# A change to a kernel

A Trainium2 kernel in Tile for eight cores. Each change is traced through the code before it is run; then its result is given, and at the end why.

## The inputs

From the reference program:

~~~python
D_MODEL = 1024
BATCH = 1
SEQ = 1024
DEPTH = 1
HEAD_DIM = 64
N_FOX_HEADS = 8
N_SB_HEADS = 8
FOX_WIDTH = N_FOX_HEADS * HEAD_DIM
SB_WIDTH = N_SB_HEADS * HEAD_DIM
MIX_WIDTH = FOX_WIDTH + SB_WIDTH
IN_COLS = 3 * FOX_WIDTH + 3 * SB_WIDTH + N_FOX_HEADS
Q_BLOCK = 128
N_MEM = 256
N_MEM_HEADS = 4
MEM_HEAD_DIM = D_MODEL // N_MEM_HEADS
D_FF = ((8 * D_MODEL // 3 + 255) // 256) * 256
CONV_WIDTH = 3
EPS = 1e-6
kernel_name = "hybrid_fox_stickbreak_memxattn_convffn"
_drawn_inputs = setup_float32
def setup_float32(seed: int = 0) -> dict:
    key = jax.random.key(0)
    ks = jax.random.split(key, 24)
    f32 = jnp.float32
    def nrm(k, shape, fan_in):
        return jax.random.normal(k, shape, f32) * (fan_in ** -0.5)
    def gain(k, shape):
        return 1.0 + 0.02 * jax.random.normal(k, shape, f32)
    return {
        "x": jax.random.normal(ks[0], (BATCH, SEQ, D_MODEL), f32),
        "mem": jax.random.normal(ks[1], (BATCH, N_MEM, D_MODEL), f32),
        "attn_norm_g": gain(ks[2], (DEPTH, D_MODEL)),
        "w_in": nrm(ks[3], (DEPTH, D_MODEL, IN_COLS), D_MODEL),
        "b_forget": jnp.linspace(1.0, 6.0, N_FOX_HEADS, dtype=f32)[None, :]
                    + 0.1 * jax.random.normal(ks[4], (DEPTH, N_FOX_HEADS), f32),
        "fox_out_g": gain(ks[5], (DEPTH, FOX_WIDTH)),
        "sb_out_g": gain(ks[6], (DEPTH, SB_WIDTH)),
        "w_out": nrm(ks[7], (DEPTH, MIX_WIDTH, D_MODEL), MIX_WIDTH),
        "xattn_norm_g": gain(ks[8], (DEPTH, D_MODEL)),
        "mem_norm_g": gain(ks[9], (DEPTH, D_MODEL)),
        "w_mq": nrm(ks[10], (DEPTH, D_MODEL, D_MODEL), D_MODEL),
        "w_mkv": nrm(ks[11], (DEPTH, D_MODEL, 2 * D_MODEL), D_MODEL),
        "w_mo": nrm(ks[12], (DEPTH, D_MODEL, D_MODEL), D_MODEL),
        "ffn_norm_g": gain(ks[13], (DEPTH, D_MODEL)),
        "w_up": nrm(ks[14], (DEPTH, D_MODEL, 2 * D_FF), D_MODEL),
        "conv_w": nrm(ks[15], (DEPTH, CONV_WIDTH, 2 * D_FF), CONV_WIDTH),
        "conv_b": 0.02 * jax.random.normal(ks[16], (DEPTH, 2 * D_FF), f32),
        "w_down": nrm(ks[17], (DEPTH, D_FF, D_MODEL), D_FF),
        "final_norm_g": gain(ks[18], (D_MODEL,)),
    }
def setup_float32(seed=0):
    import zlib
    import numpy as np
    out = dict(_drawn_inputs(seed))
    spreads = {}
    factors = {'attn_norm_g': 2.669,
     'fox_out_g': 5.226,
     'sb_out_g': 5.088,
     'xattn_norm_g': 8.0,
     'mem_norm_g': 8.0,
     'ffn_norm_g': 4.772,
     'conv_b': 4.984,
     'final_norm_g': 2.903}
    for name, (base, spread) in spreads.items():
        noise = np.random.default_rng([zlib.crc32(name.encode()), seed]).standard_normal(out[name].shape)
        drawn = base * np.exp(spread * noise) if base else spread * noise
        out[name] = __import__('jax').numpy.asarray(drawn.astype(out[name].dtype))
    for name, factor in factors.items():
        out[name] = (out[name] * factor).astype(out[name].dtype)
    return out
def setup_inputs():
    return {k: jnp.asarray(v).astype(jnp.bfloat16) for k, v in setup_float32(0).items()}
~~~

## The kernel

This version passes the check below.

~~~python
import numpy as np
import concourse.bass as bass
import concourse.tile as tile
from concourse import mybir
BF = mybir.dt.bfloat16
F32 = mybir.dt.float32
F16 = mybir.dt.float16
ACT = mybir.ActivationFunctionType
ALU = mybir.AluOpType
AX = mybir.AxisListType
RG = [list(range(8))]
EPS = 1e-6
NEG = -1.0e30
D = 1024
NF = 44
EIGHT = ("core_a", "core_b", "hbm")
HEAD = ("core_a", "core_b")
PLAN = """
~8 cnG xsq0A gaP gaeV xsq1A xep0V xpw0G xjr0V xmm0P xsq2A xep1V xpw1G xc0V xsq3A xep2G xpw2G xjr1V
xjr2V ~4 xmm1P xsq4A xep3V xpw3G xmm2P xc1V xsq5A xep4G xpw4G xjr3V wg0V ~2 xmm3P xc2A xep5G xpw5G
xjr4V wg1G xjr5V xc3A ~2 xmm5P xc5V xsq6A xmm4P q1P xc4V xsq7A xep6G xpw6G wg2G xjr6V xep7V xmm6P
qx1V msqA k1P xc6V qe1A mepV xpw7G mpwG xjr7V xmm7P ke1A ocG mjrV opV xc7A Z5P v3P v2P kp5A ve3A
mmmP sc5V ve2A k0P sb5G wq1P ke0A gnP wqe1A q0P gneA meV v0P qe0A qx0V kv1P ve0A kv0P kve1A fb0P
kve0A Z2P fbe0A Z0P kp2A v6P kp0A sc2V F4P fb1P ve6A Z1P fbe1A v1P sc0V sb2G kp1A v7P ve1A Z3P ve7A
v5P kp3A T2P sc1V sb0G ve5A Z4P aT2A v4P kp4A T5P odP ve4A Z6P odeV kp6A PV2P aT5V ob2A Z7P sb1G
sc4V T0P kp7A tbA wq0P PV5P wqe0V g1A sb4G ob5A aT0A g1vV fa1P sc6V fa0P fae1V sb6G T4P g2P fae0V
aT4A F0P g2eA sc7V sndG g3P T6P g3eA sc3V PV4P sb7G gb1P aT6A ob4A gb0P ge1A sb3G mx4V T7P PV0P ge0A
dm4V S14P ob0V aT7A F1P mx0V ex14A PV7P T1P ob7A aT1A mx1V F2P PV6P ob6A PV1P dm0V F3P dm1V ob1A
mx2V S01P S00P ex01A T3P mx3V ex00A F5P aT3A mx5V F7P PV3P dm2V oxP ob3A dm5V dm3V mx7V S06P oxeA
dm7V S04P ex06A S03P ex04A S07P ex03A S05P ex07A S02P ex05A S15P F6P ex02A O03P mx6V ex15A dm6V O01P
rd03V os03A S16P rd01V os01A S17P ex16A O02P ex17A O00P rd02V os02A rd00V O13P rd13V os00A O11P
os13A rd11V O12P ot0P os11A rd12V O10P oe0A rd10V os10A os12A ot1P oe1A
"""
def input_shard_spec():
    return {
        "b_forget": (None, EIGHT),
        "mem": (None, "hbm", None),
        "w_mq": (None, None, HEAD),
        "w_mo": (None, HEAD, None),
    }
def kernel(tc, ins, outs):
    nc = tc.nc
    out = outs[0]
    pid = nc.partition_id()
    hid = pid // 2
    x = ins["x"][0]
    w_in = ins["w_in"][0]
    mem = ins["mem"][0]
    w_mq = ins["w_mq"][0]
    w_mkv = ins["w_mkv"][0]
    w_mo = ins["w_mo"][0]
    w_out = ins["w_out"][0]
    w_up = ins["w_up"][0]
    w_down = ins["w_down"][0]
    conv_w = ins["conv_w"][0]
    conv_b = ins["conv_b"][:, :]
    from contextlib import ExitStack
    top = ExitStack()
    with top:
        cst = top.enter_context(tc.tile_pool(name="cst", bufs=1))
        sml = top.enter_context(tc.tile_pool(name="sml", bufs=1))
        big = top.enter_context(tc.tile_pool(name="big", bufs=1))
        K = 1024
        WUP_AT = [0, 8, 16, 24, 48, 32, 40, 61, 69]
        WDN_AT = [77, 81, 85, 89, 93, 97, 101, 105, 109, 113, 117]
        gp = nc.gpsimd
        SYNC, NOSYNC = mybir.DependencyClass.Sync, mybir.DependencyClass.NoSync
        def after(inst, others, cls=NOSYNC):
            for o in others:
                tc.add_manual_dep(inst.ins, o.ins.name, mybir.DependencyInfo(cls, mybir.DependencyReason.DATA))
            return inst
        table = {"load": None, "used": []}
        def tables(name):
            ld = nc.scalar.preload_act_table_set(name)
            after(ld, table["used"] + ([table["load"]] if table["load"] else []))
            table["load"], table["used"] = ld, []
        def act(*a, **k):
            i_ = after(nc.scalar.activation(*a, **k), [table["load"]])
            table["used"].append(i_)
            return i_
        tables("sigmoid_and_others")
        bulk = []
        def bulk_load(**k):
            i_ = nc.sync.dma_start(**k)
            if len(bulk) >= 3:
                after(i_, [bulk[-3]], SYNC)
            bulk.append(i_)
        P1 = [[1, 128]]
        def const(name, dt, shape=(128, 128), pool=cst):
            return pool.tile(list(shape), dt, name=name)
        onesh = const("onesh", F16)
        gp.memset(onesh[:], 1.0)
        jh = const("jh", F16)
        gp.affine_select(out=jh[:], in_=onesh[:], pattern=P1, compare_op=ALU.is_equal, fill=0.0,
                         base=-127, channel_multiplier=1)
        identh = const("identh", F16)
        gp.affine_select(out=identh[:], in_=onesh[:], pattern=P1, compare_op=ALU.is_equal, fill=0.0,
                         base=0, channel_multiplier=-1)
        mhalf = const("mhalf", F32, (128, 1))
        nc.vector.memset(mhalf[:], -0.5)
        xown = sml.tile([128, D], BF, name="xown")
        xoT = sml.tile([128, 8, 128], BF, name="xoT")
        presb = sml.tile([128, 128], F32, name="presb")
        wout = big.tile([128, 8, D], BF, name="wout", offset=81 * K)
        a_all = big.tile([128, 8, 8, 128], F16, name="a_all", offset=97 * K)
        b_all = big.tile([128, 8, D], F16, name="b_all", offset=113 * K)
        oT = sml.tile([128, 8, 128], F16, name="oT")
        oTr = sml.tile([128, 8, 128], F16, name="oTr")
        gT = cst.tile([128, 84], F32, name="gT")
        cwT = cst.tile([128, 132], F32, name="cwT")
        gfin = cst.tile([128, D], BF, name="gfin")
        ab = ExitStack()
        pa = ab.enter_context(tc.tile_pool(name="pa", bufs=1))
        wk = ab.enter_context(tc.tile_pool(name="wk", bufs=2))
        psA = ab.enter_context(tc.tile_pool(name="psA", bufs=1, space=bass.MemoryType.PSUM))
        Es = []
        for n in range(2):
            E = pa.tile([128, D + 1], F32, name=f"E{n}")
            nc.vector.memset(E[:, 0:1], 1.0)
            Es.append(E)
        def tr_ps():
            return psA.tile([128, 8, 128], F16, name="trp", tag="tr", bufs=1)
        def mm_ps():
            return psA.tile([128, 512], F32, name="mmp", tag="mm", bufs=3)
        def s_ps():
            return psA.tile([128, D], F32, name="sp", tag="s", bufs=2)
        xs = big.tile([128, 8, D], BF, name="xs", offset=16 * K)
        xT = big.tile([128, 8, D], F16, name="xT", offset=32 * K)
        wi = big.tile([128, 8, 385], BF, name="wi", offset=48 * K)
        wis = big.tile([128, 8, 385], F16, name="wis", offset=54 * K + 64)
        g0 = pa.tile([8, 128], BF, name="g0")
        g1 = pa.tile([76, 128], BF, name="g1")
        g2 = pa.tile([88, 128], BF, name="g2")
        g3 = pa.tile([44, 128], BF, name="g3")
        def rows(ap):
            return ap.flatten().rearrange("(a b) -> a b", b=128)
        def load_x(t):
            nc.sync.dma_start(out=xs[:, t, :], in_=x[t * 128:(t + 1) * 128, :])
        def load_wi(slot, j):
            nc.sync.dma_start(out=wi[:, :, slot * 64:slot * 64 + 64],
                              in_=w_in[:, bass.ds(pid * 64 + 512 * j, 64)].rearrange("(k p) c -> p k c", p=128))
        nc.scalar.dma_start(out=g0[:], in_=rows(ins["attn_norm_g"][:, :]))
        bfg = sml.tile([128, 1], BF, name="bfg")
        nc.scalar.dma_start(out=bfg[:], in_=ins["b_forget"][:, :].broadcast_to([128, 1]))
        for t in range(6):
            load_x(t)
        for slot, j in ((0, 0), (1, 3), (2, 1), (3, 4)):
            load_wi(slot, j)
        for t in range(6, 8):
            load_x(t)
        load_wi(4, 5)
        load_wi(5, 2)
        nc.sync.dma_start(out=wi[:, :, 384:385], in_=w_in[:, bass.ds(pid + 3072, 1)].rearrange("(k p) c -> p k c", p=128))
        ms = pa.tile([128, D], BF, name="ms")
        wq = big.tile([128, 8, 256], BF, name="wq", offset=61 * K)
        wkv = big.tile([128, 8, 2, 256], BF, name="wkv", offset=65 * K)
        wo = big.tile([128, 2, D], BF, name="wo", offset=73 * K)
        nc.sync.dma_start(out=ms[:], in_=mem[:, :])
        nc.sync.dma_start(out=xown[:], in_=x[bass.ds(pid * 128, 128), :])
        for j in range(2):
            nc.sync.dma_start(out=wkv[:, :, j, :],
                              in_=w_mkv[:, bass.ds(hid * 256 + 1024 * j, 256)].rearrange("(k p) c -> p k c", p=128))
        nc.sync.dma_start(out=wq[:], in_=w_mq.rearrange("(k p) c -> p k c", p=128))
        for i, n in enumerate(("xattn_norm_g", "mem_norm_g", "ffn_norm_g")):
            nc.sync.dma_start(out=g1[8 * i:8 * i + 8, :], in_=rows(ins[n][:, :]))
        nc.sync.dma_start(out=g1[24:32, 0:64], in_=ins["fox_out_g"][:, :].flatten().rearrange("(a b) -> a b", b=64))
        nc.sync.dma_start(out=g1[24:32, 64:128], in_=ins["sb_out_g"][:, :].flatten().rearrange("(a b) -> a b", b=64))
        nc.sync.dma_start(out=g1[32:76, :], in_=rows(conv_b))
        cw = rows(conv_w)
        nc.sync.dma_start(out=g2[:], in_=cw[0:88, :])
        nc.sync.dma_start(out=g3[:], in_=cw[88:132, :])
        nc.sync.dma_start(out=wo[:], in_=w_mo.rearrange("(k p) c -> p k c", p=128))
        for h2 in range(2):
            nc.sync.dma_start(out=wout[64 * h2:64 * h2 + 64, :, :],
                              in_=w_out[512 * h2:512 * h2 + 512, :].rearrange("(r p) c -> p r c", p=64))
        nc.sync.dma_start(out=gfin[:], in_=ins["final_norm_g"][:].rearrange("(o d) -> o d", o=1).broadcast_to([128, D]))
        wup = {}
        def load_up(c, pool):
            t_ = pool.tile([128, 8, 2, 256], BF, name=f"wup{c}", **({"offset": WUP_AT[c] * K} if c < 9 else {}))
            for g in range(2):
                bulk_load(out=t_[:, :, g, :],
                          in_=w_up[:, g * 2816 + c * 256:g * 2816 + c * 256 + 256].rearrange("(k p) c -> p k c", p=128))
            wup[c] = t_
        for c in range(2):
            load_up(c, big)
        onesb = const("onesb", BF)
        nc.vector.memset(onesb[:], 1.0)
        onesf = const("onesf", F32)
        nc.vector.memset(onesf[:], 1.0)
        epsx = const("epsx", F32, (128, 1))
        nc.vector.memset(epsx[:], EPS / 1024)
        epsc = const("epsc", F32, (128, 1))
        nc.vector.memset(epsc[:], EPS)
        meanb = const("meanb", BF)
        nc.vector.memset(meanb[:], 1.0 / 1024)
        zb = const("zb", BF)
        nc.vector.memset(zb[:], 0.0)
        mqks = const("mqks", BF)
        mqk = const("mqk", BF)
        mkq = const("mkq", BF)
        cumt = const("cumt", F32)
        identf = const("identf", F32)
        half = const("half", BF)
        hm8 = const("hm8", F32, (128, 8))
        hm = const("hm", F32, (128, 1))
        g_attn = cst.tile([128, 8], F32, name="g_attn")
        ncb = big.tile([128, D], F32, name="ncb", offset=48 * K)
        junk = wk.tile([128, D], BF, name="junk", tag="junk", bufs=1)
        rx = sml.tile([128, 8], F32, name="rx")
        qT = pa.tile([128, 2, D], F16, name="qT")
        nc.vector.memset(qT[64:128, 0, :], 0.0)
        nc.vector.memset(qT[0:64, 1, :], 0.0)
        kT = pa.tile([128, D], F16, name="kT")
        vv = pa.tile([128, 8, 129], F16, name="vv")
        nc.vector.memset(vv[:, :, 128:129], 1.0)
        bf32 = sml.tile([128, 1], F32, name="bf32")
        nc.vector.tensor_copy(bf32[:], bfg[:])
        tt = sml.tile([128, 8], F32, name="tt")
        nlf = sml.tile([128, 8], F32, name="nlf")
        negc = sml.tile([128, 8], F32, name="negc")
        crow = sml.tile([8, 128], F32, name="crow")
        osb = pa.tile([128, 8, 128], F16, name="osb")
        mx = sml.tile([128, 8], F32, name="mx")
        dm = pa.tile([128, 8, 128], BF, name="dm")
        a_s = pa.tile([128, 8, 128], F16, name="a_s")
        b_s = pa.tile([128, D], F16, name="b_s")
        mT = pa.tile([128, 8, 128], F16, name="mT")
        kvT = pa.tile([128, 2, 2, 128], F16, name="kvT")
        wqT = big.tile([128, 2, D], BF, name="wqT", offset=77 * K)
        gx16 = sml.tile([128, 8], F32, name="gx16")
        gm32 = sml.tile([128, 8], F32, name="gm32")
        presi = sml.tile([128, 1], F32, name="presi")
        g_x, g_mem, g_ffn, g_o = (gT[:, 8 * i:8 * i + 8] for i in range(1, 5))
        cbT = gT[:, 40:84]
        st = {}
        steps = {}
        def step(name):
            def put(fn):
                steps[name] = fn
                return fn
            return put
        def copy(e, dst, src):
            if e == "A":
                nc.scalar.copy(dst, src)
            else:
                nc.vector.tensor_copy(dst, src)
        def warm(n):
            du = mm_ps()
            for _ in range(n):
                nc.tensor.matmul(du[:], onesh[:], onesh[:].unsqueeze(1).to_broadcast([128, 4, 128]), start=True, stop=True)
        def norm_steps(p, src, r, diag, inv, ps_name):
            ss = sml.tile([128, 1], F32, name=f"{p}_s")
            se = sml.tile([128, 1], F32, name=f"{p}_e")
            @step(p[0] + "sq" + p[1:])
            def _(e):
                nc.scalar.activation(junk[:], src, ACT.Square, scale=1.0 / 1024, accum_out=ss[:])
            @step(p[0] + "ep" + p[1:])
            def _(e):
                (nc.vector if e == "V" else gp).tensor_scalar_add(se[:], ss[:], EPS / 1024)
            @step(p[0] + "pw" + p[1:])
            def _(e):
                gp.tensor_tensor(r, se[:], mhalf[:], ALU.pow)
            @step(p[0] + "jr" + p[1:])
            def _(e):
                jr = wk.tile([128, 128], F16, name="jr", tag="jr", bufs=3)
                nc.vector.tensor_scalar_mul(jr[:], diag, r)
                st[p, "jr"] = jr
            @step(p[0] + "mm" + p[1:])
            def _(e):
                tp = s_ps()
                for k in range(8):
                    nc.tensor.matmul(tp[:, k * 128:(k + 1) * 128], inv(k), st[p, "jr"][:], start=True, stop=True)
                st[ps_name] = tp
        def x_steps(t):
            i = 7 - t
            norm_steps(f"x{t}", xs[:, t, :], rx[:, t:t + 1], jh[:], lambda k: xs[:, t, k * 128:(k + 1) * 128], f"xp{t}")
            @step(f"xc{t}")
            def _(e):
                copy(e, xT[:, :, i * 128:(i + 1) * 128], st[f"xp{t}"][:].rearrange("p (k q) -> p k q", k=8))
        for t in range(8):
            x_steps(t)
        @step("cn")
        def _(e):
            gp.affine_select(out=mqks[:], in_=zb[:], pattern=P1, compare_op=ALU.is_gt,
                             fill=NEG, base=0, channel_multiplier=-1)
            gp.affine_select(out=cumt[:], in_=onesf[:], pattern=[[-1, 128]], compare_op=ALU.is_ge,
                             fill=0.0, base=0, channel_multiplier=1)
            gp.affine_select(out=mqk[:], in_=zb[:], pattern=P1, compare_op=ALU.is_ge,
                             fill=NEG, base=0, channel_multiplier=-1)
            gp.affine_select(out=mkq[:], in_=zb[:], pattern=[[-1, 128]], compare_op=ALU.is_ge,
                             fill=NEG, base=0, channel_multiplier=1)
            gp.tensor_copy(identf[:], identh[:])
            gp.memset(half[:], 0.0)
            gp.memset(half[0:64, 0:64], 1.0 / 512)
            gp.memset(half[64:128, 64:128], 1.0 / 512)
            gp.memset(hm8[:], 1.0)
            gp.memset(hm8[:, 0:1], 0.0)
            gp.tensor_copy(hm[:], hm8[:, bass.ds(pid, 1)])
        @step("ga")
        def _(e):
            st["ga"] = mm_ps()
            nc.tensor.matmul(st["ga"][:, 0:8], g0[:], identh[0:8, 0:8], start=True, stop=True)
        @step("gae")
        def _(e):
            nc.vector.tensor_scalar_mul(g_attn[:], st["ga"][:, 0:8], 1.0 / 32)
        def w_step(n, lo, hi):
            @step(f"wg{n}")
            def _(e):
                (nc.vector if e == "V" else gp).tensor_tensor(
                    wis[:, :, lo:hi], wi[:, :, lo:hi], g_attn[:].unsqueeze(2).to_broadcast([128, 8, hi - lo]), ALU.mult)
        w_step(0, 0, 128)
        w_step(1, 128, 256)
        w_step(2, 256, 385)
        def qk_steps(h):
            sl = slice(h * 512, h * 512 + 512)
            def proj(n, j):
                @step(f"{n}{h}")
                def _(e):
                    st[n, h] = ps = mm_ps()
                    for k in range(8):
                        nc.tensor.matmul(ps[:], wis[:, k, j * 128:(j + 1) * 128], xT[:, k, sl], start=(k == 0), stop=(k == 7))
            proj("q", 0)
            proj("k", 1)
            def scale_q(n, p):
                @step(f"{n}{h}")
                def _(e):
                    if e == "A":
                        nc.scalar.mul(qT[p, p.start // 64, sl], st["q", h][p, :], 0.125)
                    else:
                        nc.vector.tensor_scalar_mul(qT[p, p.start // 64, sl], st["q", h][p, :], 0.125)
            scale_q("qe", slice(0, 64))
            scale_q("qx", slice(64, 128))
            @step(f"ke{h}")
            def _(e):
                copy(e, kT[:, sl], st["k", h][:])
        qk_steps(1)
        qk_steps(0)
        def scores(i, hd, mask):
            n = D - i * 128
            zp = s_ps()
            for a in range(0, n, 512):
                e = min(n, a + 512)
                nc.tensor.matmul(zp[:, a:e], qT[:, hd, i * 128:(i + 1) * 128], kT[:, i * 128 + a:i * 128 + e],
                                 start=True, stop=(a > 0), skip_group_check=True)
            nc.tensor.matmul(zp[:, 0:128], identh[:], mask[:], start=False, stop=True, skip_group_check=True)
            return zp
        KEEP_AT = {0: 16, 1: 20, 2: 24, 3: 27.5}
        turn = []
        def attn_steps(i):
            n = D - i * 128
            nb = 8 - i
            @step(f"v{i}")
            def _(e):
                st["v", i] = ps = mm_ps()
                for k in range(8):
                    nc.tensor.matmul(ps[:, 0:129], xT[:, k, i * 128:(i + 1) * 128], wis[:, k, 256:385], start=(k == 0), stop=(k == 7))
            @step(f"ve{i}")
            def _(e):
                ps = st["v", i]
                nc.scalar.activation(tt[:, 7 - i:8 - i], ps[:, 128:129], ACT.Identity, bias=bf32[:])
                nc.scalar.copy(vv[:, i, 0:128], ps[:, 0:128])
            @step(f"Z{i}")
            def _(e):
                st["Z", i] = scores(i, 1, mqks)
            @step(f"kp{i}")
            def _(e):
                if i in KEEP_AT:
                    keep = big.tile([128, n], F32, name=f"keep{i}", offset=int(KEEP_AT[i] * K))
                else:
                    keep = pa.tile([128, n], F32, name=f"keep{i}")
                act(keep[:], st["Z", i][:, 0:n], ACT.Sigmoid, scale=-1.0)
                st["keep", i] = keep
            @step(f"sc{i}")
            def _(e):
                E = Es[len(turn) % 2]
                turn.append(i)
                st["E", i] = E
                keep = st["keep", i]
                nc.vector.tensor_tensor_scan(E[:, 1:n + 1], keep[:], keep[:], 1.0, ALU.mult, ALU.bypass)
            @step(f"sb{i}")
            def _(e):
                E = st["E", i]
                a_ = pa.tile([128, n], F16, name=f"a_{i}")
                for a in range(0, n, 512):
                    b = min(n, a + 512)
                    gp.tensor_tensor(a_[:, a:b], E[:, a:b], E[:, a + 1:b + 1], ALU.subtract)
                st["a", i] = a_
            @step(f"T{i}")
            def _(e):
                st["T", i] = tp = tr_ps()
                for j in range(nb):
                    nc.tensor.transpose(tp[:, j, :], st["a", i][:, j * 128:(j + 1) * 128], identh[:])
            @step(f"aT{i}")
            def _(e):
                st["aT", i] = aT = wk.tile([128, 8, 128], F16, name="aT", tag="aT")
                copy(e, aT[:, 0:nb, :], st["T", i][:, 0:nb, :])
            @step(f"PV{i}")
            def _(e):
                st["PV", i] = op = mm_ps()
                for j in range(nb):
                    nc.tensor.matmul(op[:, 0:64], st["aT", i][:, j, :], vv[:, i + j, 0:64], start=(j == 0), stop=(j == nb - 1))
            @step(f"ob{i}")
            def _(e):
                copy(e, osb[:, i, 64:128], st["PV", i][:, 0:64])
            @step(f"F{i}")
            def _(e):
                st["F", i] = scores(i, 0, mqk)
            @step(f"mx{i}")
            def _(e):
                nc.vector.tensor_tensor_reduce(junk[:, 0:n], st["F", i][:, 0:n], ncb[:, i * 128:D], 1.0, -3.0e38, ALU.add, ALU.max,
                                               mx[:, i:i + 1])
            @step(f"dm{i}")
            def _(e):
                nc.vector.tensor_scalar(dm[:, i, :], identh[:], mx[:, i:i + 1], -1.0, ALU.mult, ALU.mult)
        for i in range(8):
            attn_steps(i)
        @step("tb")
        def _(e):
            tables("natural_log_exp_and_others")
        @step("g1")
        def _(e):
            for n in ("ab", "ex", "ln"):
                st[n] = sml.tile([128, 8], F32, name=f"g_{n}")
            nc.scalar.activation(st["ab"][:], tt[:], ACT.Abs)
            act(st["ex"][:], st["ab"][:], ACT.Exp, scale=-1.0)
            act(st["ln"][:], st["ex"][:], ACT.Ln, bias=1.0)
        @step("g1v")
        def _(e):
            mn = sml.tile([128, 8], F32, name="g_mn")
            nc.vector.tensor_scalar_min(mn[:], tt[:], 0.0)
            nc.vector.tensor_tensor(nlf[:], st["ln"][:], mn[:], ALU.subtract)
        @step("g2")
        def _(e):
            st["g2"] = cps = mm_ps()
            nc.tensor.matmul(cps[:, 0:8], cumt[:], nlf[:], start=True, stop=False, skip_group_check=True)
            for t in range(7):
                nc.tensor.matmul(cps[:, t + 1:8], onesf[:], nlf[:, t:t + 1].to_broadcast([128, 7 - t]), start=False,
                                 stop=(t == 6), skip_group_check=True)
        @step("g2e")
        def _(e):
            nc.scalar.copy(negc[:], st["g2"][:, 0:8])
        @step("g3")
        def _(e):
            st["g3"] = rps = mm_ps()
            nc.tensor.matmul(rps[0:8, 0:128], negc[:], identf[:], start=True, stop=True)
        @step("g3e")
        def _(e):
            nc.scalar.copy(crow[:], st["g3"][0:8, 0:128])
        def row_steps(h):
            @step(f"gb{h}")
            def _(e):
                st["gb", h] = bps = mm_ps()
                for q_ in range(4):
                    t = 7 - (h * 4 + q_)
                    nc.tensor.matmul(bps[:, q_ * 128:(q_ + 1) * 128], identf[0:8, t:t + 1].to_broadcast([8, 128]), crow[:],
                                     start=True, stop=True)
            @step(f"ge{h}")
            def _(e):
                copy(e, ncb[:, h * 512:h * 512 + 512], st["gb", h][:])
        def fox_steps(h):
            base = h * 4
            row_steps(h)
            def prob(j):
                nq = min(4, j - base + 1)
                @step(f"S{h}{j}")
                def _(e):
                    st["S", h, j] = sp = mm_ps()
                    nc.tensor.matmul(sp[:, 0:nq * 128], kT[:, j * 128:(j + 1) * 128],
                                     qT[:, 0, base * 128:(base + nq) * 128], start=True, stop=False, skip_group_check=True)
                    nc.tensor.matmul(sp[:, 0:nq * 128], onesb[:], dm[:, base:base + nq, :], start=False,
                                     stop=(j - base >= 4), skip_group_check=True)
                    if j - base < 4:
                        q_ = j - base
                        nc.tensor.matmul(sp[:, q_ * 128:(q_ + 1) * 128], identh[:], mkq[:], start=False, stop=True,
                                         skip_group_check=True)
                @step(f"ex{h}{j}")
                def _(e):
                    st["pt", h, j] = pt = wk.tile([128, nq * 128], F16, name=f"pt{h}{j}", bufs=1)
                    act(pt[:], st["S", h, j][:, 0:nq * 128], ACT.Exp, bias=negc[:, 7 - j:8 - j])
            for j in range(base, 8):
                prob(j)
            def outp(q_):
                i = base + q_
                @step(f"O{h}{q_}")
                def _(e):
                    st["O", i] = op = mm_ps()
                    for j in range(i, 8):
                        nc.tensor.matmul(op[:, 0:65], st["pt", h, j][:, q_ * 128:(q_ + 1) * 128], vv[:, j, 64:129],
                                         start=(j == i), stop=(j == 7))
                @step(f"rd{h}{q_}")
                def _(e):
                    st["rd", i] = rd = wk.tile([128, 1], F32, name="rd", tag="rd")
                    nc.vector.reciprocal(rd[:], st["O", i][:, 64:65])
                @step(f"os{h}{q_}")
                def _(e):
                    nc.scalar.activation(osb[:, i, 0:64], st["O", i][:, 0:64], ACT.Copy, scale=st["rd", i][:])
            for q_ in range(4):
                outp(q_)
            @step(f"ot{h}")
            def _(e):
                st["ot", h] = tp = tr_ps()
                for i in range(base, base + 4):
                    nc.tensor.transpose(tp[:, 7 - i, :], osb[:, i, :], jh[:])
            @step(f"oe{h}")
            def _(e):
                s_ = slice(4 * (1 - h), 4 * (1 - h) + 4)
                copy(e, oT[:, s_, :], st["ot", h][:, s_, :])
        fox_steps(0)
        fox_steps(1)
        @step("gn")
        def _(e):
            st["gn"] = gps = mm_ps()
            nc.tensor.matmul(gps[:, 0:76], g1[:], identh[0:76, 0:76], start=True, stop=True)
            nc.tensor.matmul(gps[:, 128:216], g2[:], identh[0:88, 0:88], start=True, stop=True)
            nc.tensor.matmul(gps[:, 256:300], g3[:], identh[0:44, 0:44], start=True, stop=True)
        @step("gne")
        def _(e):
            gps = st["gn"]
            nc.scalar.copy(gT[:, 8:84], gps[:, 0:76])
            nc.scalar.copy(cwT[:, 0:88], gps[:, 128:216])
            nc.scalar.copy(cwT[:, 88:132], gps[:, 256:300])
        rmem = sml.tile([128, 1], F32, name="rmem")
        norm_steps("m", ms[:], rmem[:], identh[:], lambda k: ms[:, k * 128:(k + 1) * 128], "mp")
        @step("me")
        def _(e):
            nc.vector.tensor_scalar_mul(gm32[:], g_mem, 1.0 / 32)
            nc.vector.tensor_scalar_mul(gx16[:], g_x, 1.0 / 16)
            nc.vector.tensor_tensor(mT[:], st["mp"][:].rearrange("p (k q) -> p k q", k=8),
                                    gm32[:].unsqueeze(2).to_broadcast([128, 8, 128]), ALU.mult)
        def fold_steps(j):
            @step(f"kv{j}")
            def _(e):
                st["kv", j] = ps = mm_ps()
                for c in range(2):
                    for k in range(8):
                        nc.tensor.matmul(ps[:, c * 128:(c + 1) * 128], wkv[:, k, j, c * 128:(c + 1) * 128], mT[:, k, :],
                                         start=(k == 0), stop=(k == 7))
            @step(f"kve{j}")
            def _(e):
                copy(e, kvT[:, j, :, :], st["kv", j][:, 0:256])
            @step(f"wq{j}")
            def _(e):
                st["wq", j] = tp = s_ps()
                for k in range(8):
                    nc.tensor.matmul(tp[:, k * 128:(k + 1) * 128], wq[:, k, j * 128:(j + 1) * 128], identh[:], start=True, stop=True)
            @step(f"wqe{j}")
            def _(e):
                copy(e, wqT[:, j, :], st["wq", j][:])
            @step(f"fa{j}")
            def _(e):
                st["fa", j] = ps = mm_ps()
                for k4 in range(4):
                    k = j * 4 + k4
                    for c in range(2):
                        nc.tensor.matmul(ps[:, k4 * 128:(k4 + 1) * 128], wqT[:, c, k * 128:(k + 1) * 128], kvT[:, 0, c, :],
                                         start=(c == 0), stop=(c == 1))
            @step(f"fae{j}")
            def _(e):
                nc.vector.tensor_tensor(a_s[:, j * 4:j * 4 + 4, :], st["fa", j][:].rearrange("p (k m) -> p k m", k=4),
                                        gx16[:, j * 4:j * 4 + 4].unsqueeze(2).to_broadcast([128, 4, 128]), ALU.mult)
            @step(f"fb{j}")
            def _(e):
                st["fb", j] = ps = mm_ps()
                for c in range(2):
                    nc.tensor.matmul(ps[:], kvT[:, 1, c, :], wo[:, c, j * 512:j * 512 + 512], start=(c == 0), stop=(c == 1))
            @step(f"fbe{j}")
            def _(e):
                copy(e, b_s[:, j * 512:j * 512 + 512], st["fb", j][:])
        fold_steps(0)
        fold_steps(1)
        @step("snd")
        def _(e):
            with tc.collective(replica_groups=RG, shared_outs=[a_all[:], b_all[:]], sems=2) as cc:
                i0 = cc.remote_dma_broadcast_einops(a_all[:], a_s[:], remote_sem=cc.sems[0], repeat="R p k m -> S p R k m")
                i1 = cc.remote_dma_broadcast_einops(b_all[:], b_s[:], remote_sem=cc.sems[1], repeat="R p f -> S p R f")
                cc.wait_inc(cc.sems[0], i0, acquire=[a_all[:]])
                cc.wait_inc(cc.sems[1], i1, acquire=[b_all[:]])
        @step("oc")
        def _(e):
            st["ro"] = ro_ = sml.tile([128, 1], F32, name="ro_")
            gp.tensor_copy(ro_[:], rx[:, bass.ds(pid, 1)])
        @step("op")
        def _(e):
            pres = sml.tile([128, 1], F32, name="pres")
            nc.vector.tensor_scalar(pres[:], st["ro"][:], 1.0 / 32, 1.0, ALU.mult, ALU.min)
            nc.vector.reciprocal(presi[:], pres[:])
            st["dg"] = dg = wk.tile([128, 128], F32, name="dg", tag="dg", bufs=1)
            nc.vector.tensor_scalar_mul(dg[:], identf[:], pres[:])
        @step("od")
        def _(e):
            st["od"] = ps = mm_ps()
            nc.tensor.matmul(ps[:, 0:128], onesf[:], st["dg"][:], start=True, stop=True)
        @step("ode")
        def _(e):
            nc.vector.tensor_copy(presb[:], st["od"][:, 0:128])
        @step("ox")
        def _(e):
            st["ox"] = tp = s_ps()
            for k in range(8):
                nc.tensor.matmul(tp[:, k * 128:(k + 1) * 128], xown[:, k * 128:(k + 1) * 128], identh[:], start=True, stop=True)
        @step("oxe")
        def _(e):
            copy(e, xoT[:], st["ox"][:].rearrange("p (k q) -> p k q", k=8))
        with tc.manual_schedule(engines={mybir.EngineType.PE, mybir.EngineType.Activation, mybir.EngineType.DVE,
                                         mybir.EngineType.Pool}):
            for token in PLAN.split():
                if token[0] == "~":
                    warm(int(token[1:]))
                else:
                    steps[token[:-1]](token[-1])
            with tc.collective(replica_groups=RG, shared_outs=[oTr[:]], sems=1) as cc:
                i0 = cc.remote_dma_broadcast_einops(oTr[:], oT[:], remote_sem=cc.sems[0], rearrange="R p S f -> S p R f")
                cc.wait_inc(cc.sems[0], i0, acquire=[oTr[:]])
        ab.close()
        wk = top.enter_context(tc.tile_pool(name="wk2", bufs=2))
        pc = top.enter_context(tc.tile_pool(name="pc", bufs=1, reuse_waits="tile"))
        for c in range(2, 9):
            load_up(c, big)
        for c in range(9, 11):
            load_up(c, pc)
        x1T = pc.tile([128, 8, 128], F32, name="x1T")
        x2T = pc.tile([128, 8, 128], F32, name="x2T")
        h3T = pc.tile([128, 8, 130], F16, name="h3T")
        mixT = pc.tile([128, 8, 128], F16, name="mixT")
        h2T = pc.tile([128, 8, 128], F16, name="h2T")
        hsnd = pc.tile([128, 16], F16, name="hsnd")
        hrcv = pc.tile([128, 8, 16], F16, name="hrcv")
        cx = ExitStack()
        psC = cx.enter_context(tc.tile_pool(name="psC", bufs=1, space=bass.MemoryType.PSUM))
        def half_ps():
            return psC.tile([128, 4, 128], F32, name="hp", tag="h", bufs=4)
        def stat_ps():
            return psC.tile([128, 128], F32, name="st", tag="st", bufs=2)
        def rstd_act(ps, n, name):
            l_ = wk.tile([128, n], F32, name=name + "_l")
            r_ = wk.tile([128, n], F32, name=name + "_r")
            act(l_[:], ps, ACT.Ln, bias=epsc[:])
            act(r_[:], l_[:], ACT.Exp, scale=-0.5)
            return r_
        H4 = (slice(0, 4), slice(4, 8))
        sq = wk.tile([128, 8, 128], BF, name="sq", tag="sq", bufs=2)
        st = stat_ps()
        for h in H4:
            nc.scalar.activation(sq[:, h, :], oTr[:, h, :], ACT.Square)
        for r_ in range(8):
            nc.tensor.matmul(st[:], half[:], sq[:, r_, :], start=(r_ == 0), stop=(r_ == 7))
        oTg = wk.tile([128, 8, 128], F32, name="oTg", tag="f4", bufs=2)
        nc.vector.tensor_tensor(oTg[:], oTr[:], g_o.unsqueeze(2).to_broadcast([128, 8, 128]), ALU.mult)
        ro = rstd_act(st[:], 128, "ro")
        for h in H4:
            nc.vector.tensor_tensor(mixT[:, h, :], oTg[:, h, :], ro[:].unsqueeze(1).to_broadcast([128, 4, 128]), ALU.mult)
        sq1 = wk.tile([128, 8, 128], BF, name="sq1", tag="sq", bufs=2)
        st1 = stat_ps()
        for n, h in enumerate(H4):
            ps = half_ps()
            for c in range(4):
                for r_ in range(8):
                    nc.tensor.matmul(ps[:, c, :], wout[:, r_, (4 * n + c) * 128:(4 * n + c + 1) * 128], mixT[:, r_, :],
                                     start=(r_ == 0), stop=(r_ == 7))
            nc.vector.tensor_tensor(x1T[:, h, :], ps[:], xoT[:, h, :], ALU.add)
            nc.vector.tensor_tensor(h2T[:, h, :], x1T[:, h, :], presb[:].unsqueeze(1).to_broadcast([128, 4, 128]), ALU.mult)
            nc.scalar.activation(sq1[:, h, :], x1T[:, h, :], ACT.Square)
        for k in range(8):
            nc.tensor.matmul(st1[:, 0:1], sq1[:, k, :], meanb[:, 0:1], start=(k == 0), stop=(k == 7))
        r1 = rstd_act(st1[:, 0:1], 1, "r1")
        scl = sml.tile([128, 1], F32, name="scl")
        nscl = sml.tile([128, 1], F32, name="nscl")
        nc.vector.tensor_tensor(scl[:], r1[:], presi[:], ALU.mult)
        nc.vector.tensor_scalar_mul(nscl[:], scl[:], -1.0)
        lps = [psC.tile([128, 512], F32, name="lp", tag="h", bufs=4) for _ in range(2)]
        for n in range(2):
            for hf in range(2):
                for k in range(4 * n, 4 * n + 4):
                    nc.tensor.matmul(lps[hf][:], h2T[:, k, :], a_all[:, 4 * hf:4 * hf + 4, k, :], start=(k == 0), stop=(k == 7))
        pn = wk.tile([128, 8, 128], F16, name="pn", tag="pn", bufs=1)
        mx4 = sml.tile([128, 4], F32, name="mx4")
        nm4 = sml.tile([128, 4], F32, name="nm4")
        den = sml.tile([128, 4], F32, name="den")
        rden = sml.tile([128, 4], F32, name="rden")
        pe = wk.tile([128, 4, 256], F16, name="pe", tag="pe", bufs=1)
        pT = wk.tile([128, 8, 128], F16, name="pT", tag="pT", bufs=1)
        tp = psC.tile([128, 8, 128], F16, name="tp2", tag="t", bufs=1)
        for hf in range(2):
            h2 = slice(2 * hf, 2 * hf + 2)
            nc.vector.tensor_reduce(mx4[:, h2], lps[hf][:].rearrange("p (h m) -> p h m", h=2), AX.X, ALU.max)
            nc.vector.tensor_scalar_mul(nm4[:, h2], mx4[:, h2], nscl[:])
            for h in range(2):
                g = 2 * hf + h
                act(pe[:, g, :], lps[hf][:, h * 256:h * 256 + 256], ACT.Exp, bias=nm4[:, g:g + 1],
                                     scale=scl[:], accum_out=den[:, g:g + 1])
            nc.vector.reciprocal(rden[:, h2], den[:, h2])
            for h in range(2):
                g = 2 * hf + h
                nc.vector.tensor_scalar_mul(pn[:, 2 * g:2 * g + 2, :], pe[:, g, :].rearrange("p (a m) -> p a m", a=2), rden[:, g:g + 1])
            for k in range(4 * hf, 4 * hf + 4):
                nc.tensor.transpose(tp[:, k, :], pn[:, k, :], identh[:])
            nc.vector.tensor_copy(pT[:, H4[hf], :], tp[:, H4[hf], :])
        sq2 = wk.tile([128, 8, 128], BF, name="sq2", tag="sq", bufs=2)
        st2 = stat_ps()
        for n, h in enumerate(H4):
            ps = half_ps()
            for c in range(4):
                for k in range(8):
                    nc.tensor.matmul(ps[:, c, :], b_all[:, k, (4 * n + c) * 128:(4 * n + c + 1) * 128], pT[:, k, :],
                                     start=(k == 0), stop=(k == 7))
            nc.vector.tensor_tensor(x2T[:, h, :], ps[:], x1T[:, h, :], ALU.add)
            nc.scalar.activation(sq2[:, h, :], x2T[:, h, :], ACT.Square)
        for k in range(8):
            nc.tensor.matmul(st2[:], meanb[:], sq2[:, k, :], start=(k == 0), stop=(k == 7))
        x2g = wk.tile([128, 8, 128], F32, name="x2g", tag="f4", bufs=2)
        nc.vector.tensor_tensor(x2g[:], x2T[:], g_ffn.unsqueeze(2).to_broadcast([128, 8, 128]), ALU.mult)
        r2 = rstd_act(st2[:], 128, "r2")
        nc.vector.tensor_tensor(hsnd[:].rearrange("p (k q) -> p k q", k=8), x2g[:, :, 126:128],
                                r2[:, 126:128].unsqueeze(1).to_broadcast([128, 8, 2]), ALU.mult)
        with tc.collective(replica_groups=RG, shared_outs=[hrcv[:]], sems=1) as cc:
            i0 = cc.remote_dma_broadcast_einops(hrcv[:], hsnd[:], remote_sem=cc.sems[0], repeat="R p f -> S p R f")
            cc.wait_inc(cc.sems[0], i0, acquire=[hrcv[:]])
        for h in H4:
            nc.vector.tensor_tensor(h3T[:, h, 2:130], x2g[:, h, :], r2[:].unsqueeze(1).to_broadcast([128, 4, 128]), ALU.mult)
        nc.vector.tensor_scalar_mul(h3T[:, :, 0:2], hrcv[:].rearrange("p s f -> p (s f)")[:, bass.ds((pid + 7) % 8 * 16, 16)]
                                    .rearrange("p (k q) -> p k q", k=8), hm[:])
        cx.close()
        wdn = []
        for c in range(11):
            t_ = big.tile([128, 2, D], BF, name=f"wdn{c}", offset=WDN_AT[c] * K)
            bulk_load(out=t_[:], in_=w_down[c * 256:(c + 1) * 256, :].rearrange("(j p) c -> p j c", p=128))
            wdn.append(t_)
        tables("silu_and_others")
        fx = ExitStack()
        psF = fx.enter_context(tc.tile_pool(name="psF", bufs=1, space=bass.MemoryType.PSUM))
        d0 = psF.tile([128, 512], F32, name="d0", tag="d0")
        d1 = psF.tile([128, 512], F32, name="d1", tag="d1")
        for k in range(8):
            dd = (d0, d1)[k // 4]
            nc.tensor.matmul(dd[:, k % 4 * 128:k % 4 * 128 + 128], x2T[:, k, :], identf[:], start=(k % 4 == 0), stop=False,
                             skip_group_check=True)
        def up_main(j, lo):
            u = psF.tile([128, 130], F32, name="u", tag="u", bufs=6)
            g, jj = divmod(j, 22)
            w = wup[jj // 2]
            for k in range(8):
                nc.tensor.matmul(u[:, lo:130], w[:, k, g, jj % 2 * 128:jj % 2 * 128 + 128], h3T[:, k, lo:130],
                                 start=(k == 0), stop=(k == 7))
            return u
        def up_halo(j, u):
            g, jj = divmod(j, 22)
            w = wup[jj // 2]
            for k in range(8):
                nc.tensor.matmul(u[:, 0:2], w[:, k, g, jj % 2 * 128:jj % 2 * 128 + 128], h3T[:, k, 0:2],
                                 start=(k == 0), stop=(k == 7))
        def conv(j, u):
            y0 = wk.tile([128, 128], F32, name="y0", tag="y0", bufs=3)
            nc.scalar.activation(y0[:], u[:, 2:130], ACT.Identity, bias=cbT[:, j:j + 1], scale=cwT[:, 88 + j:89 + j])
            y1 = wk.tile([128, 128], F32, name="y1", tag="y1", bufs=3)
            nc.vector.scalar_tensor_tensor(y1[:], u[:, 1:129], cwT[:, 44 + j:45 + j], y0[:], ALU.mult, ALU.add)
            y2 = wk.tile([128, 128], BF, name="y2", tag="y2", bufs=4)
            nc.vector.scalar_tensor_tensor(y2[:], u[:, 0:128], cwT[:, j:j + 1], y1[:], ALU.mult, ALU.add)
            return y2
        def down(j, act):
            for hf, dd in enumerate((d0, d1)):
                nc.tensor.matmul(dd[:], act[:], wdn[j // 2][:, j % 2, hf * 512:hf * 512 + 512], start=False, stop=(j == 21),
                                 skip_group_check=True)
        pend = []
        us = {}
        EARLY = 3
        for j in range(EARLY):
            for jj in (j, j + 22):
                us[jj] = up_main(jj, 2)
        for j in range(22):
            ys = []
            for jj in (j, j + 22):
                if j < EARLY:
                    up_halo(jj, us[jj])
                else:
                    us[jj] = up_main(jj, 0)
                ys.append(conv(jj, us[jj]))
            sg = wk.tile([128, 128], BF, name="sg", tag="sg")
            act(sg[:], ys[0][:], ACT.Silu)
            gv = wk.tile([128, 128], BF, name="gv", tag="gv", bufs=4)
            nc.gpsimd.tensor_tensor(gv[:], sg[:], ys[1][:], ALU.mult)
            pend.append((j, gv))
            if len(pend) > 2:
                down(*pend.pop(0))
        while pend:
            down(*pend.pop(0))
        y = pc.tile([128, D], BF, name="y")
        junk2 = wk.tile([128, 512], BF, name="junk2", tag="junk2", bufs=1)
        ss3 = sml.tile([128, 2], F32, name="ss3")
        for hf, dd in enumerate((d0, d1)):
            nc.scalar.activation(junk2[:], dd[:], ACT.Square, scale=1.0 / 32, accum_out=ss3[:, hf:hf + 1])
        v3 = sml.tile([128, 1], F32, name="v3")
        nc.vector.scalar_tensor_tensor(v3[:], ss3[:, 0:1], EPS, ss3[:, 1:2], ALU.add, ALU.add)
        r3 = sml.tile([128, 1], F32, name="r3")
        nc.gpsimd.tensor_tensor(r3[:], v3[:], mhalf[:], ALU.pow)
        for hf, dd in enumerate((d0, d1)):
            s_ = slice(hf * 512, hf * 512 + 512)
            nc.vector.scalar_tensor_tensor(y[:, s_], dd[:], r3[:], gfin[:, s_], ALU.mult, ALU.mult)
        yall = big.tile([128, 8, D], BF, name="yall", offset=0)
        with tc.collective(replica_groups=RG, shared_outs=[yall[:]], sems=1) as cc:
            i0 = cc.remote_dma_broadcast_einops(yall[:], y[:], remote_sem=cc.sems[0], repeat="R p f -> S p R f")
            cc.wait_inc(cc.sems[0], i0, acquire=[yall[:]])
        for r_ in range(8):
            nc.sync.dma_start(out=out[0, r_ * 128:(r_ + 1) * 128, :], in_=yall[:, r_, :])
        fx.close()
~~~

## The check

Each version is built for the chip and then run in the instruction-level simulator with its race detector on. The run must end, and the outputs must be finite and agree with the reference within bounds. A version can fail by a data race, a semaphore race, a deadlock, NaN or inf, wrong values, a read of memory that it has not written, or a refusal by the build. The simulator fills memory that was never written with NaN and refuses most reads of bytes that still belong to an earlier tile. Tile gives a tile its slot at its first write; tiles of one tag take their slots in the order in which the code first writes them, while other ready work may be reordered; a deadlock over slots is found when the kernel is built. The race detector takes semaphore waits and drains, with what follows from them, as order. Queue order serves between TensorE's matmuls and transposes, except in the row-tile case below; on another engine it does not order a compute instruction's write after an earlier compute instruction's read, whatever the distance. It also counts as data races, when nothing orders them, two engines on one PSUM bank and 32-partition quadrant, reads included; two matmuls from different row tiles of one tiling mode into one bank and quadrant; and two Pool instructions in which different Q7 cores both read or both write the same 16 partitions, the cores being counted from each operand's start partition. A wait on an engine's compute instruction covers its earlier compute instructions. Most reads of SBUF or PSUM bytes last written under another tensor's name are refused, padding included.

## Change 1, to the kernel above

~~~diff
--- before.py
+++ after.py
@@ -2,6 +2,12 @@
 import concourse.bass as bass
 import concourse.tile as tile
 from concourse import mybir
+from concourse.libnrt import (
+    TRN2_NUM_CORES_PER_NODE,
+    PhysicalAddress,
+    get_dma_mask_from_physical,
+    logical_to_physical_core_id,
+)
 BF = mybir.dt.bfloat16
 F32 = mybir.dt.float32
 F16 = mybir.dt.float16
@@ -31,6 +37,17 @@
 rd03V os03A S16P rd01V os01A S17P ex16A O02P ex17A O00P rd02V os02A rd00V O13P rd13V os00A O11P
 os13A rd11V O12P ot0P os11A rd12V O10P oe0A rd10V os10A os12A ot1P oe1A
 """
+def routes(node):
+    n = TRN2_NUM_CORES_PER_NODE
+    phys = [logical_to_physical_core_id(lg, node, trn_type="TRN2") for lg in range(n)]
+    out = {}
+    for lg, ps in enumerate(phys):
+        pd = phys[lg - lg % 8]
+        mask = get_dma_mask_from_physical(ps, pd)
+        mine = [e for e in range(16) if mask >> e & 1][:8]
+        assert len(mine) == 8 and pd // 8 == ps // 8
+        out[ps] = (lg % 8, pd, sum(1 << e for e in mine))
+    return out
 def input_shard_spec():
     return {
         "b_forget": (None, EIGHT),
@@ -796,9 +813,18 @@
             s_ = slice(hf * 512, hf * 512 + 512)
             nc.vector.scalar_tensor_tensor(y[:, s_], dd[:], r3[:], gfin[:, s_], ALU.mult, ALU.mult)
         yall = big.tile([128, 8, D], BF, name="yall", offset=0)
+        n_core = TRN2_NUM_CORES_PER_NODE
+        same = routes(0) == routes(1)
         with tc.collective(replica_groups=RG, shared_outs=[yall[:]], sems=1) as cc:
-            i0 = cc.remote_dma_broadcast_einops(yall[:], y[:], remote_sem=cc.sems[0], repeat="R p f -> S p R f")
-            cc.wait_inc(cc.sems[0], i0, acquire=[yall[:]])
-        for r_ in range(8):
-            nc.sync.dma_start(out=out[0, r_ * 128:(r_ + 1) * 128, :], in_=yall[:, r_, :])
+            for arm in tc.SwitchCoreId([mybir.EngineType.Pool], n=n_core if same else 4 * n_core):
+                rank, dst, mask = routes(arm.node_id_4 & 1)[arm.pa.phys]
+                pa_ = PhysicalAddress.from_phys(dst)
+                cc.remote_dma_fused([bass.RemoteDMATransfer(
+                    dma_engine_mask=mask, srcs=[y[:]],
+                    dsts=[bass.Dst(yall[:, rank, :], rid=pa_.rid, pnc=pa_.pnc, write_sem=cc.sems[0].sem)])])
+                if rank == 0:
+                    cc.wait_inc(cc.sems[0], 64, acquire=[yall[:]])
+        with tc.If(pid == 0):
+            for r_ in range(8):
+                nc.sync.dma_start(out=out[0, r_ * 128:(r_ + 1) * 128, :], in_=yall[:, r_, :])
         fx.close()
~~~

### Trace

1. Hunks in order.
 - Imports: four names from `concourse.libnrt`; no buffer.
 - `routes(node)`: a host-side table, physical core -> (rank, destination physical core, engine mask).
 - `n_core`, `same`: host-side values that set the number of switch arms.
 - Final collective: `remote_dma_broadcast_einops` of `y` into `yall` on all eight cores becomes one `remote_dma_fused` per core into slot `rank` of one core's `yall`; `cc.sems[0]` is waited only by rank 0, for 64.
 - Store: the eight `nc.sync.dma_start` into `out` move under `tc.If(pid == 0)`.
 - No PSUM bank, pool tag or tile shape changes.

2. `routes` by hand. For `lg = 0`, `pd = phys[0]` and the tuple is (0, phys[0], mask). For `lg = 3`, `lg - lg % 8 = 0`, so the destination is again phys[0] and the rank is 3. For `lg = 7` the rank is 7. For `lg = 8` a new group begins with destination phys[8] and rank 0. Each group of eight therefore sends to its own first core, and ranks 0..7 occur once each. `assert ... pd // 8 == ps // 8` checks on the host that both ends share a chip. The table is keyed by physical id, and the arm looks it up by `arm.pa.phys`, so key and lookup agree even where logical order is permuted.

3. Is the core that receives the core that stores? The receiver is logical `lg % 8 == 0`; the store tests `pid == 0`. The kernel uses `pid` as the position in `RG = [list(range(8))]`: `xown` loads `x[pid * 128 ...]`, and the halo reads slot `(pid + 7) % 8` of `hrcv`, which the broadcast fills in replica order `R`. With the group starting at a multiple of eight, position 0 is rank 0. Row block `r_` of `out` comes from `yall[:, r_, :]`, filled by rank `r_`, whose `y` holds rows `r_*128`. This agrees if logical id modulo eight is the partition id; the printed lines neither map them otherwise nor define the function.

4. Shapes and bytes. `y[:]` is [128, 1024] bf16, 2 KiB per partition. `yall[:, rank, :]` is also [128, 1024], at 2 KiB times rank: rank 0 at 0..2 KiB, rank 3 at 6..8 KiB, rank 7 at 14..16 KiB. The eight destinations are disjoint and cover all 16 KiB. Both operands are SBUF, and dim 0 alone walks partitions. No cast and no transpose occurs, so the DMA form itself asks nothing special of Pool.

5. Semaphore count. The question is whether 64 means all data landed. `mine` holds exactly eight engines, by the slice `[:8]` and the assert `len(mine) == 8`. The Trainium skill (DMA: Bandwidth & Descriptors) says each participating engine's last descriptor adds a strongly ordered +1 after that engine's data. Eight engines times eight senders give 64, rank 0's send to itself included, since rank 0 also runs the transfer before its `if`. Partial counts: seven complete senders give 56, and the last sender's eight increments are all needed for 64. No subset reaches the threshold early, so the warning about two DMAs sharing one semaphore does not bite: the wait needs the full sum. The same page says that ordinary local SWDGE posts from all sixteen engines, but here the engine mask is explicit. Whether the fused call's step per engine is one is not printed; at one, the wait is exact.

6. Do the other seven cores hang or leave something unwaited? On ranks 1..7 no write reaches their `cc.sems[0]`, because every `Dst` names `pa_` of the group's first core. They have no `wait_inc`, since `if rank == 0` is decided on the host per arm. A wait there would have starved; its absence is consistent. On rank 0 the wait follows its own send in the same Pool arm, and peers' sends do not depend on rank 0 having passed the wait. No cycle appears.

7. Is core 0's `yall` free when a peer writes? Bytes 0..16 KiB belonged to `wup0` (0..8 KiB) and `wup1` (8..16 KiB). Their last readers are the `up_main`/`up_halo` matmuls at jj up to 3 and at 22 to 25. `shared_outs=[yall[:]]` is still declared on the collective, and the ready signals of a collective come from its opening, outside the switch. Within core 0, its `y` further depends on the last `down`, which follows all up matmuls. A faster peer needs core 0's ready signal, and `tc.collective` with the same `shared_outs` still sends it. This closes on the retained argument.

8. Is `y` safe at the source? `y` is written by two VectorE instructions, one per half, before the collective; `srcs=[y[:]]` is the tracked operand, so Pool must wait for both halves. Nothing writes `y` later, and no tile is first written after it except `yall`, at a fixed place in `big`. An unfinished read therefore meets no overwriter.

9. The sync-queue reads. `acquire=[yall[:]]` stands in the rank 0 arms, and the DMA reads `yall[:, r_, :]` after the collective. Tile blocks are scheduled as units, and with that acquire the read under `tc.If(pid == 0)` follows the switch. On core 0 the wait of 64 precedes it. On cores 1..7 the `If` skips the reads, so no stale `wup` bytes are read there. Only reading `yall` there could have been a fault of stale memory, and the predicate shuts that off.

10. The `out` of cores 1..7. Earlier each core stored all eight row blocks; now only position 0 does. If each core's copy were compared, seven would be unwritten and NaN. The printed input spec has no output counterpart, and how copies are gathered is not printed. Every core previously wrote an identical, full result, so a replicated result read from the first core is served by one writer, but the lines do not settle it.

11. Arms and build. `n_core if same else 4 * n_core` arms hold one transfer each, on Pool only; `routes(arm.node_id_4 & 1)` supplies the parity wherever the two tables differ. Each `routes` key set covers every physical core of the node, so no lookup misses. No SBUF is added. `n3`-like names do not clash: `rank`, `dst`, `mask` and `pa_` are fresh, and the pool `pa` is not overwritten.

12. Weighing. Routes, slots and ordering agree, and the 64 follows from eight engines on eight senders. The riskiest new access is the sync read of `yall` on core 0, closed by `cc.wait_inc(cc.sems[0], 64, acquire=[yall[:]])`. The residual doubt is the unwritten `out` on seven cores, which would show as NaN if compared; a smaller one is the step of the fused semaphore. The forecast is a pass.

Verdict before the run: it passes the check (chance of passing: 70 in 100).

### Result

The version passed the check.

## Why change 1 passed

A near version read memory that it had not written, or went out of bounds:

~~~text
concourse.bass_interp.WorkerFailure: Worker process crashed during simulation: 8 (exit code 1)
Worker 8 raised RuntimeError: Attempt to read data for sbuf tensor yall_2296 (id: 382) accessed memory that's potentially conflicting with
- wup0_190 (line 196, id: 36)
~~~

From that version to this one:

~~~diff
--- before.py
+++ after.py
@@ -825,5 +825,6 @@
                 if rank == 0:
                     cc.wait_inc(cc.sems[0], 64, acquire=[yall[:]])
-        for r_ in range(8):
-            nc.sync.dma_start(out=out[0, r_ * 128:(r_ + 1) * 128, :], in_=yall[:, r_, :])
+        with tc.If(pid == 0):
+            for r_ in range(8):
+                nc.sync.dma_start(out=out[0, r_ * 128:(r_ + 1) * 128, :], in_=yall[:, r_, :])
         fx.close()
~~~

After the change each core's `y` goes to one core only: `routes` gives every rank the destination `phys[lg - lg % 8]`, and the `Dst` names `yall[:, rank, :]` there. The other seven cores of a group get no write to their own `yall`, whose 16 KiB at `offset=0` last held `wup0` (0 to 8 KiB) and `wup1` (8 to 16 KiB). The easiest break was therefore the store. `with tc.If(pid == 0):` keeps the `nc.sync.dma_start(out=out[0, ...], in_=yall[:, r_, :])` reads on the receiving core.

The near version differs only by that line. Its message shows `yall_2296` read while the bytes still conflict with `wup0_190`, as expected where no peer wrote. That "Worker 8" is a non-receiving core is likely; the numbering is not printed. The deciding rule is the check's: most reads of bytes last written under another tensor's name are refused, this DMA's read of `yall` among them.

On the receiver, eight senders with eight engines each give 64. `cc.wait_inc(cc.sems[0], 64, acquire=[yall[:]])` executes nothing itself; it makes the later reads of `yall` wait. After the arms join, the wait is for the largest announced count, and the join pads the arms that announce none, so ranks 1 to 7 do not starve.

On a chip. No chip run of this version is shown, and a pass in the simulator leaves that open.

The trace in hindsight. The forecast was right. Step 9 decided it: it named the `yall` read on cores 1..7 as the stale-memory risk and the predicate that closes it; the near run bears this out.

Step 6 is false in "On rank 0 the wait follows its own send in the same Pool arm": `cc.wait_inc` runs nothing on Pool, and the later `yall` reads carry the wait. It also missed that the join pads the arms without a count.

Step 5's one-per-engine step was a guess; the pass agrees with 8 × 8 = 64. Step 7's ready signal and step 3's map from logical id to `pid` rested on unprinted lines; the pass supports both. Step 10's doubt about seven unwritten copies of `out` is settled for this check.

To carry over. When an all-to-all broadcast becomes a gather to one core, check that every later read of the gathered buffer runs only on the core that receives it, and that the awaited count equals senders times increments per sender.
